# A change to a kernel

A Trainium2 kernel in raw Bass. Each change is traced through the code before it is run; then its result is given, and at the end why.

## The inputs

From the reference program:

~~~python
D_MODEL = 1024
BATCH = 1
SEQ = 512
DEPTH = 2
DEC_BATCH = 8
DEC_SEQ = 1
PAST_LEN = 2048
PAGE_SIZE = 128
MIX_HALF = D_MODEL // 2
SC_WIDTH = MIX_HALF
SC_K = 3
GLA_HEADS = 4
GLA_DV = MIX_HALF // GLA_HEADS
GLA_DK = GLA_DV // 2
GLA_RANK = 16
GLA_TAU = 16.0
GLA_CHUNK = 16
FOX_HEADS = 8
FOX_HD = MIX_HALF // FOX_HEADS
Q_BLOCK = 128
FOX_BIAS_LO = 3.0
FOX_BIAS_HI = 12.0
CF_WIDTH = MIX_HALF
CF_K = 31
D_FF = ((8 * D_MODEL + 3 * 256 - 1) // (3 * 256)) * 256
DN_ALPHA = (2 * DEPTH) ** 0.25
DN_BETA = (8 * DEPTH) ** -0.25
EPS = 1e-5
AB_SPLITS = (SC_WIDTH, SC_WIDTH, SC_WIDTH, GLA_HEADS * GLA_DK, GLA_HEADS * GLA_DK, GLA_HEADS * GLA_DV, GLA_HEADS * GLA_DV, GLA_RANK)
CD_SPLITS = (FOX_HEADS * FOX_HD, FOX_HEADS * FOX_HD, FOX_HEADS * FOX_HD, FOX_HEADS, CF_WIDTH, CF_WIDTH)
F32 = jnp.float32
kernel_name = 'hybrid_conv_gla_fox_conformer_step'
~~~

The reference program's inputs, by name, type and shape:

~~~text
x_prompt: float32 [1, 512, 1024]
x_sample: float32 [8, 1, 1024]
state_conv_a: float32 [8, 2, 512]
state_gla: float32 [8, 4, 64, 128]
cache_k: float32 [160, 128, 8, 64]
cache_v: float32 [160, 128, 8, 64]
cache_logf: float32 [160, 128, 8]
state_conv_d: float32 [8, 30, 512]
page_table: int32 [8, 16]
ab_w_in: float32 [1024, 3088]
ab_conv_w: float32 [3, 512]
gla_w_gate2: float32 [16, 256]
gla_b_gate: float32 [256]
gla_norm_g: float32 [128]
ab_w_out: float32 [1024, 1024]
cd_w_in: float32 [1024, 2568]
fox_b_f: float32 [8]
cf_conv_w: float32 [31, 512]
cf_conv_b: float32 [512]
cf_ln_g: float32 [512]
cf_ln_b: float32 [512]
cd_w_out: float32 [1024, 1024]
ffn_w_in: float32 [2, 1024, 5632]
ffn_w_out: float32 [2, 2816, 1024]
ln_g: float32 [2, 2, 1024]
ln_b: float32 [2, 2, 1024]
~~~

## The kernel

This version passes the check below. Parts that the changes do not touch are left out, as marked.

~~~python
from contextlib import ExitStack
import numpy as np
import concourse.bass as bass
from concourse import mybir
F32 = mybir.dt.float32
F32R = mybir.dt.float32r
BF16 = mybir.dt.bfloat16
I32 = mybir.dt.int32
ALU = mybir.AluOpType
ACT = mybir.ActivationFunctionType
AX = mybir.AxisListType.X
P = 128
D = 1024
KD = D // P
TP = 512
TS = 8
T = TP + TS
HT = T // 2
NB = 8
PAGES = 16
PHYS = 160
# ... lines 22 to 28 left out
LEVELS = 7
CF_TAPS = 31
# ... lines 31 to 33 left out
TILES_CD = 20
AB_V, AB_Q, AB_K, AB_G, AB_CG, AB_HV, AB_BG = 0, 4, 6, 8, 12, 16, 20
CD_Q, CD_K, CD_V, CD_GATE, CD_A = 0, 4, 8, 12, 16
# ... lines 37 to 46 left out
def bass_hybrid_step(nc, A, O):
    with ExitStack() as ctx:
        base = (nc.sbuf_base + 31) // 32 * 32
        def at(name, shape, offset, dt=F32):
            return nc.alloc_sbuf_tensor_at(name, shape, dt, offset=base + offset)
        def sem(name):
            return ctx.enter_context(nc.semaphore(name))
        TB = T * 4
        x = at("x", [P, KD, T], 0)
        o_xs = KD * TB
# ... lines 57 to 66 left out
        small = [o_s]
        def keep(name, shape, dt=F32):
            n = int(np.prod(shape[1:])) * (2 if dt == BF16 else 4)
            t = at(name, shape, small[0], dt)
            small[0] += (n + 31) // 32 * 32
            return t
        par = keep("par", [P, PARAM_COLS])
        con = keep("con", [P, CONST_COLS])
        imask = keep("imask", [P, IMASK_COLS], I32)
        table = keep("table", [1, NB * PAGES], I32)
        ident_b = keep("ident_b", [P, P], BF16)
        causal_b = keep("causal_b", [P, P], BF16)
        rstd = keep("rstd", [P, T])
# ... lines 80 to 85 stand in the diff
        small_d = keep("small_d", [P, 64])
        tiny = keep("tiny", [P, 16])
        zeros = keep("zeros", [P, P])
        eps_c = keep("eps_c", [P, 1])
        assert base + small[0] <= nc.sbuf_usable_end, (base + small[0], nc.sbuf_usable_end)
        def par_of(name, w):
            return par[:, PARAM_AT[name]:PARAM_AT[name] + w]
        ident = con[:, 0:128]
        ones = con[:, 128:256]
        later = con[:, 256:384]
        scan_on = con[:, 384:896]
# ... lines 97 to 102 stand in the diff
        assert base + small[0] <= nc.sbuf_usable_end, (base + small[0], nc.sbuf_usable_end)
        pj = at("pj", [P, TILES_AB, T], o_z)
        o_g = o_z + TILES_AB * TB
# ... lines 106 to 122 left out
        vsam = at("vsam", [NB, 512], o_xs + 24640)
        assert 28800 + 4160 <= 2 * KD * TB
        pj2 = at("pj2", [P, TILES_CD, T], o_z)
        U_PAD = CF_TAPS - 1
        upad = at("upad", [P, 4, U_PAD + TP], o_z + CD_A * TB)
# ... lines 128 to 135 stand in the diff
        ext_d = at("ext_d", [P, 4, TS, 31], o_k + 32768 + 8448)
        prod_d = at("prod_d", [P, 4, TS, 31], o_k + 32768 + 8448 + 3968)
        assert TILES_CD * TB + 384 + 32768 + 8448 + 7936 <= zone
        vtok2 = at("vtok2", [P, GC, 512], o_xs)
        prob = at("prob", [P, 2, 512], o_xs + 8192)
        prob_t = at("prob_t", [P, 2, 512], o_xs + 12288)
        q_st = at("q_st", [P, 512], o_xs + 16384)
        v_st = at("v_st", [P, GC, P], o_xs + 18432)
        grow = at("grow", [P, 512], o_xs + 20480)
# ... lines 145 to 151 stand in the diff
        state_in = sem("state_in")
        conv_d_in = sem("conv_d_in")
        w_landed = [sem(f"w_landed{i}") for i in range(RAW)]
# ... lines 155 to 159 left out
        acc_free = [sem(f"acc_free{i}") for i in range(2)]
        dve_own = sem("dve_own")
        act_own = sem("act_own")
        pool_own = sem("pool_own")
        setup = sem("setup")
# ... lines 165 to 179 left out
        logf_sent = sem("logf_sent")
        r_sum, r_copied, z_sum, z_pre, z_log, log_a = (sem(n) for n in ("r_sum", "r_copied", "z_sum", "z_pre", "z_log", "log_a"))
        v_turned, v_tok = sem("v_turned"), sem("v_tok")
# ... lines 183 to 185 left out
        kv_sum, state_c, o_sum, o_copied = (sem(n) for n in ("kv_sum", "state_c", "o_sum", "o_copied"))
        sam_decay, vsam_turned, vsam_copied, vb_sum, vb_used, sam_state, sam_o = (
            sem(n) for n in ("sam_decay", "vsam_turned", "vsam_copied", "vb_sum", "vb_used", "sam_state", "sam_o"))
# ... lines 189 to 196 stand in the diff
        page_in = [sem(f"page_in{i}") for i in range(4)]
        lf_in = sem("lf_in")
        pages_free = sem("pages_free")
        s_ready_all, m_turned, m_diag, m_cast, s_shifted, p_all, l_part, l_sum, pv_all, self_cast = (
            sem(n) for n in ("s_ready_all", "m_turned", "m_diag", "m_cast", "s_shifted", "p_all", "l_part", "l_sum", "pv_all", "self_cast"))
        d_sig, d_u, d_biased, d_silu, y_cd = (sem(n) for n in ("d_sig", "d_u", "d_biased", "d_silu", "y_cd"))
        block = ctx.enter_context(nc.Block())
        PH = {}
# ... lines 205 to 214 left out
        def _(sp):
            for c in range(2):
                sp.dma_start(x[:, 4 * c:4 * c + 4, :], A["xt"][:, 4 * c:4 * c + 4, :]).then_inc(x_in, 16)
            sp.dma_start(par[:], A["params"]).then_inc(par_in, 16)
            sp.dma_start(con[:], A["consts"]).then_inc(par_in, 16)
            def weights(name, i, first=False):
                s, _, _, _ = PH[name]
                b = BLOCKS.get(name, KD)
                for j in range(RAW):
                    if not first:
                        sp.wait_ge(w_rest, s + 4 * i + j + 1 - RAW)
                    src = A["w_" + name][bass.ds(4 * i + j, 1)].rearrange("o p n -> p (o n)")
                    sp.dma_start(raw[:, j, 0:b * P], src).then_inc(w_landed[j], 16)
            weights("ab_in", 0, first=True)
            sp.dma_start(imask[:], A["imask"]).then_inc(state_in, 16)
            sp.dma_start(table[:], A["table"]).then_inc(state_in, 16)
            sp.dma_start(conv_a_state[:], A["conv_a_state"]).then_inc(state_in, 16)
            sp.dma_start(gla_s0[:], A["gla_state"]).then_inc(state_in, 16)
            with sp.Fori(1, 6) as i:
                weights("ab_in", i)
            with sp.Fori(0, 2) as i:
                weights("ab_out", i)
            sp.wait_ge(state_in, 64)
# ... lines 238 to 264 stand in the diff
            with sp.Fori(0, 4) as i:
                weights("f1_out", i)
            sp.wait_ge(ln_out, 4 * KD + 4)
            sp.dma_start(O["y"], x[:]).then_inc(y_sent, 16)
            sp.wait_ge(y_sent, 16)
            sp.wait_ge(out_sent, 16 * OUT_CD)
        @block.scalar
        def _(act):
            own = [0]
            def link(ins):
                own[0] += 1
                ins.then_inc(act_own, 1)
                act.wait_ge(act_own, own[0])
            act.wait_ge(par_in, 32)
            nc.scalar.activation(ident_b[:], ident, ACT.Copy)
# ... lines 280 to 285 stand in the diff
                nc.scalar.activation(wh[:, j % SPLIT, 0:b * P], raw[:, j, 0:b * P], ACT.Copy).then_inc(w_rounded, 1)
            def next_rounded(name, i, j, last):
                s, slots, _, _ = PH[name]
# ... lines 289 to 296 left out
            def product(name, tile):
                n = PH[name][1] // 4
                if n > 1:
                    with act.Fori(0, n - 1) as i:
                        for j in range(4):
                            next_rounded(name, i, j, False)
                            tile(i, j)
                for j in range(4):
                    next_rounded(name, n - 1, j, True)
                    tile(n - 1, j)
            def nothing(i, j):
                pass
            def split_rows(src, k, done):
                nc.scalar.activation(xh[:, k, :], src, ACT.Copy).then_inc(x_hi, 1)
# ... lines 311 to 350 left out
            for t in range(2):
                last = nc.scalar.activation(halves(zpre[:, t, :]), ps[:, 4 + 2 * t:6 + 2 * t, 0:HT], ACT.Identity,
# ... lines 353 to 358 left out
            for c in range(GC):
                last = nc.scalar.activation(vtok[:, c, :], ps[:, c, :], ACT.Copy)
            last.then_inc(v_tok, 1)
            act.wait_ge(vsam_turned, 1)
            act.wait_ge(log_a, 1)
            nc.scalar.activation(vsam[:], ps[0:NB, 7, :], ACT.Copy).then_inc(vsam_copied, 1)
# ... lines 365 to 372 left out
            for c in range(GC):
                last = nc.scalar.activation(kwtok[:, c, :], ps[:, 4 + c // 2, 256 * (c % 2):256 * (c % 2) + 256], ACT.Copy)
            last.then_inc(kw_tok, 1)
            for c in range(GC):
                act.wait_ge(o_sum, c + 1)
                nc.scalar.activation(gla_o[:, :, P * c:P * c + P].rearrange("p (a c) t -> p c a t", c=2),
                                     ps[:, 2 * (c % 2):2 * (c % 2) + 2, 0:256].rearrange("p c (a t) -> p c a t", a=2),
                                     ACT.Copy).then_inc(o_copied, 1)
# ... lines 381 to 391 left out
            product("ab_out", nothing)
            act.wait_ge(out_sent, 16 * OUT_AB)
            normal_rows(0, 0)
            split_x(0)
            product("f0_in", gate_up("f0_in"))
# ... lines 397 to 409 stand in the diff
            last.then_inc(v_tok, 1)
            act.wait_ge(acc_free[1], PH["cd_in"][2] // 2 + 10 + 1)
            act.wait_ge(acc_free[0], PH["cd_in"][2] // 2 + 10 + 1)
            nc.scalar.activation(pj2[:, CD_GATE:CD_GATE + 4, :], pj2[:, CD_GATE:CD_GATE + 4, :], ACT.Sigmoid).then_inc(d_sig, 1)
# ... lines 414 to 420 left out
            def pt_copy(hp, u):
# ... lines 422 to 425 left out
                nc.scalar.activation(prob_t[:, u % 2, 0:P * (tt + 1)], ps[:, 2 + u % 2, 0:P * (tt + 1)], ACT.Copy)\
                    .then_inc(pt_copied, 1)
            with act.Fori(0, 4) as hp:
                exps(hp, 0)
                for u in range(8):
# ... lines 431 to 436 stand in the diff
            act.wait_ge(s_shifted, 1)
            nc.scalar.activation(s_all[:], s_all[:], ACT.Exp).then_inc(p_all, 1)
            act.wait_ge(d_u, 1)
            for k in range(4):
                nc.scalar.activation(pj2[:, CD_GATE + k, :], pj2[:, CD_GATE + k, :], ACT.Identity,
# ... lines 442 to 455 left out
        def _(pool):
            def rest(n, j, b):
                pool.wait_ge(w_rounded, n + 1)
                nc.gpsimd.tensor_tensor(wl[:, j % SPLIT, 0:b * P], raw[:, j, 0:b * P],
                                        wh[:, j % SPLIT, 0:b * P].bitcast(F32), ALU.subtract).then_inc(w_rest, 1)
# ... lines 461 to 469 left out
            def product(name, tile=None):
                n = PH[name][1] // 4
                with pool.Fori(0, n - 1) as i:
                    for j in range(4):
                        next_rest(name, i, j, False)
                        if tile:
                            tile(i, j)
                for j in range(4):
                    next_rest(name, n - 1, j, True)
                    if tile:
                        tile(n - 1, j)
            def hidden(name):
                m0 = 0 if name == "f0_in" else 22
                def tile(i, j):
                    if j % 2 == 1:
                        m = i * 2 + j // 2
                        pool.wait_ge(hid_hi, m0 + m + 1)
                        nc.gpsimd.tensor_tensor(hl[:, bass.ds(m, 1), :].rearrange("p o n -> p (o n)"), hid_t[:],
                                                hh[:, bass.ds(m, 1), :].rearrange("p o n -> p (o n)").bitcast(F32),
                                                ALU.subtract).then_inc(hid_split, 1)
                return tile
            nc.gpsimd.memset(zeros[:], 0.0)
            nc.gpsimd.memset(eps_c[:], EPS).then_inc(setup, 1)
# ... lines 493 to 496 left out
            pool.dma_start(O["conv_a_p"], pj[:, AB_CG:AB_CG + 4, TP - 2:TP]).then_inc(out_sent, 16)
            pool.dma_start(O["conv_a_s"], conv_a_state[:]).then_inc(out_sent, 16)
            pool.wait_ge(state_c, GC)
            pool.dma_start(O["gla_p"], gla_s[:, GC - 1]).then_inc(out_sent, 16)
            pool.wait_ge(sam_state, 1)
            pool.dma_start(O["gla_s"], gla_s0[:]).then_inc(out_sent, 16)
            product("ab_out")
            product("f0_in", hidden("f0_in"))
            product("f0_out")
            product("cd_in")
            pool.wait_ge(acc_free[1], PH["cd_in"][2] // 2 + 10 + 1)
            pool.wait_ge(acc_free[0], PH["cd_in"][2] // 2 + 10 + 1)
# ... lines 509 to 515 stand in the diff
            product("cd_out")
            product("f1_in", hidden("f1_in"))
            product("f1_out")
        @block.tensor
        def _(pe):
            pe.sem_inc(slot_used, SPLIT)
            pe.sem_inc(p_turned, 2)
            pe.sem_inc(pv_done, 2)
            pe.sem_inc(pages_free, 4)
# ... lines 525 to 530 left out
            def product(name):
                s, slots, t, _ = PH[name]
                def body(i):
                    for j in range(4):
                        n = s + i * 4 + j
                        pe.wait_ge(w_rest, n + 1)
                        if name in BLOCKS:
                            par2, tile, first, lastk = j // 2, t // 2 + i, j % 2 == 0, j % 2 == 1
                            if first:
                                pe.wait_ge(acc_free[par2], tile + 1)
                            out = [ps[:, 2 * par2 + h, 0:HT] for h in range(2)]
                            for k in range(HALF_KF):
                                kk = k + (0 if first else HALF_KF)
                                mm = three(out, j % 2, kk, k, hh, hl, first and k == 0, lastk and k == HALF_KF - 1)
                            mm.then_inc(slot_used, 1)
                        else:
                            pe.wait_ge(acc_free[j % 2], t // 2 + i * 2 + j // 2 + 1)
                            out = [ps[:, 2 * (j % 2) + h, 0:HT] for h in range(2)]
                            for k in range(KD):
                                mm = three(out, j % 2, k, k, xh, xl, k == 0, k == KD - 1)
                            mm.then_inc(slot_used, 1)
                with pe.Fori(0, slots // 4) as i:
                    body(i)
# ... lines 554 to 611 left out
            for part in range(2):
                pe.wait_ge(lv_kept, LEVELS - 1 + part)
                for u in range(8):
                    c, hp, r0 = u // 2, u % 2, 64 * part
                    b0 = (4 + 2 * ((LEVELS + part) % 2)) + (u % 8) // 4
# ... lines 617 to 681 left out
            mm.then_inc(f_sum, 1)
            pe.wait_ge(x_split, 4 * KD)
            product("cd_in")
            pe.wait_ge(acc_free[0], PH["cd_in"][2] // 2 + 10 + 1)
            pe.wait_ge(acc_free[1], PH["cd_in"][2] // 2 + 10 + 1)
# ... lines 687 to 690 left out
            pe.wait_ge(later_in, 1)
# ... lines 692 to 697 left out
            mm.then_inc(later_sum, 1)
            pe.wait_ge(self_in, 1)
            nc.tensor.matmul(ps[0:1, 5, 0:64], ones[:, 0:1], small_a[:], start=True, stop=True).then_inc(self_sum, 1)
            def scores(hp, u):
                n = hp * 8 + u
                h2, tt = u // 4, u % 4
                r0, w = 64 * h2, P * (tt + 1)
                pe.wait_ge(exp_done, n + 1)
                out = ps[:, u % 2, 0:w]
# ... lines 707 to 717 stand in the diff
                    h2, tt = u // 4, u % 4
# ... lines 719 to 724 stand in the diff
                        mm = nc.tensor.transpose(ps[:, 2 + u % 2, P * c:P * c + P], prob[:, u % 2, P * c:P * c + P], ident)
                    mm.then_inc(p_turned, 1)
                    pe.wait_ge(pt_copied, n + 3)
                    if u == 0:
                        pe.wait_ge(o_evac, hp)
                    for c in range(tt + 1):
# ... lines 731 to 748 stand in the diff
            nc.tensor.matmul(ps[:, 6, 0:64], ones[0:64, :], small_b[0:64, :], start=True, stop=True).then_inc(m_cast, 1)
            pe.wait_ge(l_part, 1)
# ... lines 751 to 767 stand in the diff
            column_sums(3, x_rows, KD)
            pe.wait_ge(x_split, 6 * KD)
            product("f1_in")
            pe.wait_ge(hid_split, 44)
            product("f1_out")
            column_sums(4, x_rows, KD)
        @block.vector
        def _(dve):
            own = [0]
            V = nc.vector
            def link(ins):
                own[0] += 1
                ins.then_inc(dve_own, 1)
                dve.wait_ge(dve_own, own[0])
            dve.sem_inc(acc_free[0], 1)
            dve.sem_inc(acc_free[1], 1)
            def acc(j):
                return ps[:, 2 * (j % 2):2 * (j % 2) + 2, 0:HT]
            def copy_tiles(name, dst):
                s, _, _, tiles = PH[name]
                with dve.Fori(0, tiles // 2) as i:
                    for j in range(2):
                        dve.wait_ge(slot_used, i * 2 + (SPLIT + s + j + 1))
                        V.tensor_copy(dst[:, bass.ds(i * 2 + j, 1), :].rearrange("p o (h n) -> p (o h) n", h=2), acc(j))\
                            .then_inc(acc_free[j], 1)
            def residual_tiles(name):
                s, slots, t, tiles = PH[name]
                for m in range(tiles):
                    dve.wait_ge(slot_used, SPLIT + s + (m + 1) * slots // tiles)
                    V.scalar_tensor_tensor(out=halves(x[:, m, :]), in0=halves(x[:, m, :]), scalar=ALPHA, in1=acc(m),
                                           op0=ALU.mult, op1=ALU.add).then_inc(acc_free[m % 2], 1)
                dve.wait_ge(acc_free[0], (t + tiles) // 2 + 1)
                dve.wait_ge(acc_free[1], (t + tiles) // 2 + 1)
                dve.sem_inc(ln_in, tiles)
            def rest_rows(src, lo):
                for k in range(KD):
                    dve.wait_ge(x_hi, lo + k + 1)
                    V.tensor_tensor(xl[:, k, :], src(k), xh[:, k, :].bitcast(F32), ALU.subtract).then_inc(x_split, 1)
            def normalise(idx, src, n):
                dve.wait_ge(ln_sum, idx + 1)
                for k in range(n):
                    V.scalar_tensor_tensor(out=halves(src(k)), in0=ps[:, 4:6, 0:HT], scalar=-1.0 / (P * n),
                                           in1=halves(src(k)), op0=ALU.mult, op1=ALU.add).then_inc(ln_centered, 1)
# ... lines 811 to 842 left out
            for t in range(2):
                last = V.tensor_tensor_scan(gcum[:, t, :], scan_on, loga[:, t, 0:TP], 0.0, ALU.mult, ALU.add)
# ... lines 845 to 898 left out
            for c in range(GC):
# ... lines 900 to 902 left out
                for hp in range(2):
                    for h2 in range(2):
                        r = slice(64 * h2, 64 * h2 + 64)
                        src = ps[r, 4 + c, 256 * hp + P * h2:256 * hp + P * h2 + P]
                        if c == 0:
                            last = V.tensor_copy(gla_s[r, 0, hp, :], src)
                        else:
                            last = V.scalar_tensor_tensor(out=gla_s[r, c, hp, :], in0=gla_s[r, c - 1, hp, :],
# ... lines 911 to 914 left out
            for b in range(NB):
                dve.wait_ge(vb_sum, b // 4 + 1)
                for h2 in range(2):
                    r = slice(64 * h2, 64 * h2 + 64)
                    last = V.tensor_tensor(gla_kv[r, b], ps[r, 4 + b % 4, :].rearrange("p (a c v) -> p a c v", a=2, c=2)[:, :, h2, :],
                                           pj[r, AB_K:AB_K + 2, TP + b:TP + b + 1].to_broadcast([64, 2, P]), ALU.mult)
                if b == 3:
                    last.then_inc(vb_used, 1)
# ... lines 923 to 925 left out
            V.tensor_tensor(gla_s0[:], gla_s0[:], gla_kv[:], ALU.add).then_inc(sam_state, 1)
            U, Y = AB_CG, AB_HV
            link(V.tensor_tensor(pj[:, U:U + 4, :], pj[:, U:U + 4, :], pj[:, Y:Y + 4, :], ALU.mult))
            wa = par_of("conv_a", 12).rearrange("p (t j) -> p t j", j=3)
            for t in range(4):
                last = V.tensor_scalar(pj[:, Y + t, :], pj[:, U + t, :], wa[:, t, 2:3], None, ALU.mult)
            link(last)
            for s in (1, 2):
                for t in range(4):
                    V.scalar_tensor_tensor(out=pj[:, Y + t, s:TP], in0=pj[:, U + t, 0:TP - s], scalar=wa[:, t, 2 - s:3 - s],
                                           in1=pj[:, Y + t, s:TP], op0=ALU.mult, op1=ALU.add)
                    last = V.scalar_tensor_tensor(out=pj[:, Y + t, TP:T], in0=conv_a_state[:, t, :, 2 - s], scalar=wa[:, t, 2 - s:3 - s],
# ... lines 938 to 940 left out
            V.tensor_copy(conv_a_state[:, :, :, 1], pj[:, U:U + 4, TP:T]).then_inc(conv_a_ready, 1)
# ... lines 942 to 950 left out
            V.tensor_tensor(gla_o[:], gla_o[:], pj[:, AB_G:AB_G + 4, :], ALU.mult).then_inc(y_ab, 1)
            rest_rows(lambda k: pj[:, AB_HV + k, :] if k < 4 else gla_o[:, k - 4, :], KD)
            residual_tiles("ab_out")
            normalise(0, x_rows, KD)
            rest_rows(x_rows, 2 * KD)
            hidden("f0_in")
# ... lines 957 to 985 stand in the diff
            dve.wait_ge(lf_in, 16 * PAGES * NB)
            lfp = lf_pages[:].rearrange("p g b h -> p g (b h)")
            V.memset(lf_later[:, PAGES - 1, :], 0.0)
            link(V.tensor_copy(lf_later[:, PAGES - 2, :], lfp[:, PAGES - 1, :]))
# ... lines 990 to 998 stand in the diff
                last = V.tensor_scalar(qblk[r, :, :, h2], pj2[r, CD_Q:CD_Q + 4, TP:T], 64 ** -0.5, None, ALU.mult)
            link(last)
            V.tensor_tensor(small_a[:].rearrange("p (a b c) -> p a b c", a=4, b=NB), qblk[:],
                            pj2[:, CD_K:CD_K + 4, TP:T][:, :, :, None].to_broadcast([P, 4, NB, 2]), ALU.mult).then_inc(self_in, 1)
            link(V.memset(s_all[:, :, :, PAGES], NEG))
            dve.wait_ge(self_sum, 1)
            V.tensor_copy(s_all[0:1, :, :, PAGES].rearrange("p b (a c) -> p b a c", a=4),
                          ps[0:1, 5, 0:64].rearrange("p (a b c) -> p b a c", a=4, b=NB)).then_inc(s_ready_all, 1)
            dve.wait_ge(d_sig, 1)
            U = CD_GATE
# ... lines 1009 to 1016 stand in the diff
                dve.wait_ge(s_ready, hp * 8 + u + 1)
                V.tensor_reduce(tiny[:, u % 2:u % 2 + 1], ps[:, u % 2, 0:P * (tt + 1)], AX, ALU.max, negate=True).then_inc(neg_max, 1)
            o0 = own[0]
            with dve.Fori(0, 4) as hp:
                dve.wait_ge(pv_done, hp * 8 + 2)
                V.tensor_scalar(q_st[:], pj2[:, bass.ds(hp, 1), 0:TP].rearrange("p o n -> p (o n)"), 64 ** -0.5, None, ALU.mult)
                V.tensor_copy(k_st[:], pj2[:, bass.ds(hp + CD_K, 1), 0:TP].rearrange("p o n -> p (o n)"))
                V.tensor_copy(v_st[:], vtok2[:, :, bass.ds(hp * P, P)])
# ... lines 1025 to 1030 stand in the diff
                    if u < 7:
                        unit_max(hp, u + 1)
                    dve.wait_ge(exp_done, hp * 8 + u + 3)
                    V.reciprocal(tiny[:, 4 + u % 2:5 + u % 2], tiny[:, 2 + u % 2:3 + u % 2]).then_inc(dve_own, 1)
# ... lines 1035 to 1063 stand in the diff
            dve.wait_ge(m_turned, 2)
            link(V.tensor_reduce(small_c[0:64, 0:1], ps[0:64, 5, 0:P], AX, ALU.max))
            V.tensor_scalar(small_b[0:64, :], ident[0:64, 0:64], small_c[0:64, 0:1], None, ALU.mult).then_inc(m_diag, 1)
            dve.wait_ge(m_cast, 1)
            V.tensor_tensor(sa, sa, ps[:, 6, 0:64][:, :, None].to_broadcast([P, 64, PAGES + 1]), ALU.subtract).then_inc(s_shifted, 1)
            dve.wait_ge(p_all, 1)
# ... lines 1070 to 1090 stand in the diff
            rest_rows(lambda k: pj2[:, k if k < 4 else CD_GATE + k - 4, :], 4 * KD)
            residual_tiles("cd_out")
            normalise(3, x_rows, KD)
            rest_rows(x_rows, 5 * KD)
# ... lines 1095 to 1113 left out
def _constants():
    c = np.zeros((P, CONST_COLS), np.float32)
    i = np.arange(P)
    c[:, 0:128] = np.eye(P)
    c[:, 128:256] = 1.0
    c[:, 256:384] = i[:, None] > i[None, :]
# ... lines 1120 to 1125 stand in the diff
        half = P >> (l + 1)
        t = i[(i % (2 * half)) >= half]
        s = i[:, None]
        m[:, 64 * l:64 * l + 64] = (s // (2 * half) == t // (2 * half)) & (s % (2 * half) < half)
    m[:, 64 * LEVELS:] = np.eye(P)
    return c, m
def kernel(x_prompt, x_sample, state_conv_a, state_gla, cache_k, cache_v, cache_logf, state_conv_d, page_table,
# ... lines 1133 to 1186 left out
    A, O, feed = {}, {}, {}
    for name, a in arrays.items():
        a = np.ascontiguousarray(a)
        feed[f"in_{name}"] = a
        A[name] = nc.dram_tensor(f"in_{name}", a.shape, _mybir.dt.from_np(a.dtype), kind="ExternalInput").ap()
    for name, shape in _OUTS.items():
        O[name] = nc.dram_tensor(f"out_{name}", shape, F32, kind="ExternalOutput").ap()
# ... lines 1194 to 1198 left out
    y, kt, vt, lf = rows(o["y"]), rows(o["kt"]), rows(o["vt"]), o["logf"].T
# ... lines 1200 to 1210 left out
~~~

## The check

Each version is built for the chip and then run in the instruction-level simulator with its race detector on. The run must end, and the outputs must be finite and agree with the reference within bounds. A version can fail by a data race, a semaphore race, a deadlock, NaN or inf, wrong values, a read of memory that it has not written, or a refusal by the build. The simulator fills memory that was never written with NaN and refuses most reads of bytes that still belong to an earlier tile.

## Change 1, to the kernel above

~~~diff
--- before.py
+++ after.py
@@ -80,6 +80,7 @@
         conv_a_state = keep("conv_a_state", [P, 4, TS, 2])
         lf_pages = keep("lf_pages", [P, PAGES, NB, 8])
         qblk = keep("qblk", [P, 4, NB, 2])
+        q_wide = keep("q_wide", [P, 2, 4 * 34])
         small_a = keep("small_a", [P, 64])
         small_b = keep("small_b", [P, 64])
         small_c = keep("small_c", [P, 64])
@@ -97,6 +98,7 @@
         pick = con[:, 896:904]
         hh = at("hh", [P, KF, T], o_z, F32R)
         hl = at("hl", [P, KF, T], o_z + KF * TB, F32R)
+        o_gate_t = small[0]
         gate_t = keep("gate_t", [P, T])
         hid_t = keep("hid_t", [P, T])
         squares = at("squares", [P, KD, T], o_z)
@@ -128,8 +130,10 @@
         o_k = o_z + TILES_CD * TB + 384
         assert 4 * (U_PAD + TP) * 4 <= 4 * TB + 384
         pages = at("pages", [P, 4, 4, 512], o_k)
-        lf_later = at("lf_later", [P, PAGES, 64], o_k)
-        frow = [at(f"frow{i}", [40, T], o_k + 4096 + i * TB) for i in range(6)]
+        o_d = o_k + 32768
+        lf_later = at("lf_later", [P, PAGES, 64], o_d)
+        frow = [at(f"frow{i}", [40, T], o) for i, o in enumerate((o_gate_t, o_gate_t + TB, o_d + 8448, o_d + 8448 + TB,
+                                                                  o_d + 8448 + 2 * TB))]
         squares_d = at("squares_d", [P, 4, T], o_k)
         s_all = at("s_all", [P, NB, 8, PAGES + 1], o_k + 32768)
         decay = at("decay", [P, NB, 8, PAGES], o_k + 32768 + 4352)
@@ -145,7 +149,10 @@
         hrow = at("hrow", [P, 512], o_xs + 22528)
         hsel = at("hsel", [P, 2, 512], o_xs + 24576)
         k_st = at("k_st", [P, 512], o_xs + 28672)
-        assert 28672 + 2048 <= 2 * KD * TB
+        score_rows = at("score_rows", [P, 512], o_xs + 30720)
+        assert 30720 + 2048 <= 2 * KD * TB
+        p_blocks = at("p_blocks", [P, 2, PAGES, 32], o_xs + 8192)
+        v_rows = at("v_rows", [P, 2, 512], o_xs + 12288)
         ps = ctx.enter_context(nc.psum_tensor("ps", [P, 8, 512], F32))
         x_in = sem("x_in")
         par_in = sem("par_in")
@@ -189,8 +196,9 @@
         rms_squared, rms_sum, rms_eps, rms_std, g_silu, y_ab = (
             sem(n) for n in ("rms_squared", "rms_sum", "rms_eps", "rms_std", "g_silu", "y_ab"))
         conv_a_ready = sem("conv_a_ready")
-        f_sum, f_pre, f_log, f_done, later_in, later_sum, decay_ready = (
-            sem(n) for n in ("f_sum", "f_pre", "f_log", "f_done", "later_in", "later_sum", "decay_ready"))
+        f_sum, f_pre, f_log, f_done, later_in, later_sum, decay_ready, rows_used, q_staged, ks_copied, kt_done, p_staged, v_masked = (
+            sem(n) for n in ("f_sum", "f_pre", "f_log", "f_done", "later_in", "later_sum", "decay_ready", "rows_used", "q_staged", "ks_copied",
+                          "kt_done", "p_staged", "v_masked"))
         fox_staged, s_ready, neg_max, exp_done, p_ready, p_turned, pt_copied, pv_done, o_evac = (
             sem(n) for n in ("fox_staged", "s_ready", "neg_max", "exp_done", "p_ready", "p_turned", "pt_copied", "pv_done", "o_evac"))
         self_in, self_sum = sem("self_in"), sem("self_sum")
@@ -238,27 +246,41 @@
             with sp.Fori(0, NB) as i:
                 weights("f0_in", i)
                 for g in range(PAGES):
-                    page = sp.value_load(table[0:1, bass.ds(i * PAGES + g, 1)], min_val=0, max_val=PHYS - 1)
+                    if g % 8 == 0:
+                        ids = nc.values_load_multi_w_load_instructions(
+                            table[0:1, bass.ds(i * PAGES + g, 8)], engines=(mybir.EngineType.SP,),
+                            min_val=0, max_val=PHYS - 1)[1]
                     sp.dma_start(lf_pages[:, g, bass.ds(i, 1), :].rearrange("p o h -> p (o h)"),
-                                 A["cache_logf"][bass.ds(page, 1)].rearrange("o p h -> p (o h)")).then_inc(lf_in, 16)
+                                 A["cache_logf"][bass.ds(ids[g % 8], 1)].rearrange("o p h -> p (o h)")).then_inc(lf_in, 16)
             with sp.Fori(NB, 11) as i:
                 weights("f0_in", i)
             with sp.Fori(0, 4) as i:
                 weights("f0_out", i)
-            with sp.Fori(0, 5) as i:
+            with sp.Fori(0, 4) as i:
                 weights("cd_in", i)
+            def page_ids(at_):
+                return nc.values_load_multi_w_load_instructions(
+                    table[0:1, bass.ds(at_, 8)], engines=(mybir.EngineType.SP,), min_val=0, max_val=PHYS - 1)[1]
+            def load_pages(cache, used, b):
+                for s in range(4):
+                    if s % 2 == 0:
+                        ids = page_ids(b * PAGES + 4 * s)
+                    sp.wait_ge(pages_free, b * 4 + (used + s + 1))
+                    for g in range(4):
+                        sp.dma_start(pages[:, s, g, :], cache[bass.ds(ids[4 * (s % 2) + g], 1)].rearrange("o p n -> p (o n)"))\
+                          .then_inc(page_in[s], 16)
+            def key_pages(b0, b1):
+                with sp.Fori(b0, b1) as b:
+                    load_pages(A["cache_kt"], 0, b)
+            key_pages(0, 1)
+            weights("cd_in", 4)
             weights("cd_out", 0)
-            sp.wait_ge(decay_ready, 1)
+            key_pages(1, NB)
+            sp.wait_ge(rows_used, 1)
             sp.wait_ge(logf_sent, 16)
             sp.dma_start(ext_d[:, :, :, 0:CF_TAPS - 1], A["conv_d_state"]).then_inc(conv_d_in, 16)
-            for which, cache in enumerate((A["cache_kt"], A["cache_v"])):
-                with sp.Fori(0, NB) as b:
-                    for s in range(4):
-                        sp.wait_ge(pages_free, 32 * which + b * 4 + s + 1)
-                        for g in range(4):
-                            page = sp.value_load(table[0:1, bass.ds(b * PAGES + 4 * s + g, 1)], min_val=0, max_val=PHYS - 1)
-                            sp.dma_start(pages[:, s, g, :], cache[bass.ds(page, 1)].rearrange("o p n -> p (o n)"))\
-                              .then_inc(page_in[s], 16)
+            with sp.Fori(0, NB) as b:
+                load_pages(A["cache_v"], 32, b)
             weights("cd_out", 1)
             with sp.Fori(0, 11) as i:
                 weights("f1_in", i)
@@ -280,6 +302,7 @@
             nc.scalar.activation(causal_b[:], con[:, 904:1032], ACT.Copy).then_inc(setup, 1)
             act.sem_inc(exp_done, 2)
             act.sem_inc(pt_copied, 2)
+            act.sem_inc(ks_copied, 2)
             def rounded(i4, n, j, b):
                 act.wait_ge(w_landed[j], i4)
                 act.wait_ge(slot_used, n + 1)
@@ -397,13 +420,13 @@
             product("f0_out", nothing)
             normal_rows(1, 1)
             split_x(KD)
-            product("cd_in", nothing)
             act.wait_ge(f_sum, 1)
             link(nc.scalar.activation(halves(frow[0][:]), ps[0:40, 4:6, 0:HT], ACT.Identity,
                                       bias=par[0:40, PARAM_AT["b_f"]:PARAM_AT["b_f"] + 1]))
             link(nc.scalar.activation(frow[1][:], frow[0][:], ACT.Abs))
             link(nc.scalar.activation(frow[1][:], frow[1][:], ACT.Exp, scale=-1.0))
             nc.scalar.activation(frow[2][:], frow[1][:], ACT.Ln, bias=1.0).then_inc(f_log, 1)
+            product("cd_in", nothing)
             act.wait_ge(v_turned, 2)
             for c in range(GC):
                 last = nc.scalar.activation(vtok2[:, c, :], ps[:, c, :], ACT.Copy)
@@ -431,6 +454,10 @@
                     if u < 7:
                         exps(hp, u + 1)
                     pt_copy(hp, u)
+                    if u % 4 == 3:
+                        act.wait_ge(pages_free, hp * 8 + (u + 5))
+                        act.wait_ge(kt_done, hp * 2 + u // 4)
+                        nc.scalar.activation(score_rows[:], ps[:, 5 + 2 * (u // 4), :], ACT.Copy).then_inc(ks_copied, 1)
                 act.wait_ge(pv_done, hp * 8 + 10)
                 nc.scalar.activation(pj2[:, bass.ds(hp, 1), 0:TP].rearrange("p o n -> p (o n)"), ps[:, 4, :], ACT.Copy)\
                     .then_inc(o_evac, 1)
@@ -509,7 +536,7 @@
             pool.dma_start(O["kt"], pj2[:, CD_K:CD_K + 4, :]).then_inc(out_sent, 16)
             pool.dma_start(O["vt"], pj2[:, CD_V:CD_V + 4, :]).then_inc(out_sent, 16)
             pool.wait_ge(f_done, 1)
-            pool.dma_start(O["logf"], frow[3][0:8, :]).then_inc(logf_sent, 16)
+            pool.dma_start(O["logf"], frow[2][0:8, :]).then_inc(logf_sent, 16)
             pool.wait_ge(d_u, 1)
             pool.dma_start(O["conv_d_p"], upad[:, :, TP:TP + CF_TAPS - 1]).then_inc(out_sent, 16)
             pool.dma_start(O["conv_d_s"], ext_d[:, :, :, 1:CF_TAPS]).then_inc(out_sent, 16)
@@ -707,11 +734,23 @@
                 nc.tensor.matmul(out, q_st[r0:r0 + 64, P * tt:P * tt + P], k_st[r0:r0 + 64, 0:w], start=True, stop=False)
                 nc.tensor.matmul(out, grow[:, P * tt:P * tt + P], hsel[:, h2, 0:w], start=False, stop=False)
                 nc.tensor.matmul(ps[:, u % 2, P * tt:w], ident_b[:], causal_b[:], start=False, stop=True).then_inc(s_ready, 1)
+            def key_slot(hp, u):
+                two, s = u // 4, u % 4
+                if s == 0:
+                    pe.wait_ge(q_staged, hp * 2 + (two + 1))
+                    pe.wait_ge(ks_copied, hp * 2 + (two + 1))
+                pe.wait_ge(page_in[s], hp * 128 + (64 * two + 64))
+                for pair in range(4):
+                    for g in range(4):
+                        mm = nc.tensor.matmul(ps[32 * g:32 * g + 32, 5 + 2 * two, P * s:P * s + P],
+                                              q_wide[:, two, 32 * pair:32 * pair + 32], pages[:, s, g, P * pair:P * pair + P],
+                                              start=pair == 0, stop=pair == 3)
+                mm.then_inc(pages_free, 1)
+            pe.wait_ge(v_tok, 2)
+            pe.wait_ge(setup, 2)
+            pe.wait_ge(s_ready_all, 1)
             with pe.Fori(0, 4) as hp:
                 pe.wait_ge(fox_staged, hp + 1)
-                if True:
-                    pe.wait_ge(v_tok, 2)
-                    pe.wait_ge(setup, 2)
                 scores(hp, 0)
                 for u in range(8):
                     n = hp * 8 + u
@@ -719,6 +758,7 @@
                     r0 = 64 * h2
                     if u < 7:
                         scores(hp, u + 1)
+                    key_slot(hp, u)
                     pe.wait_ge(p_ready, n + 1)
                     pe.wait_ge(pt_copied, n + 1)
                     for c in range(tt + 1):
@@ -731,18 +771,12 @@
                         mm = nc.tensor.matmul(ps[r0:r0 + 64, 4, P * tt:P * tt + P], v_st[:, c, r0:r0 + 64],
                                               prob_t[:, u % 2, P * c:P * c + P], start=c == 0, stop=c == tt)
                     mm.then_inc(pv_done, 1)
-            pe.wait_ge(s_ready_all, 1)
-            pe.wait_ge(o_evac, 4)
-            with pe.Fori(0, NB) as b:
-                for s in range(4):
-                    pe.wait_ge(page_in[s], b * 64 + 64)
-                    for g in range(4):
-                        for hp in range(4):
-                            a = 32 * hp + 2 * (4 * s + g)
-                            mm = nc.tensor.matmul(ps[:, bass.ds(b, 1), a:a + 2].rearrange("p o n -> p (o n)"),
-                                                  pages[:, s, g, P * hp:P * hp + P],
-                                                  qblk[:, hp, bass.ds(b, 1), :].rearrange("p o n -> p (o n)"), start=True, stop=True)
-                    mm.then_inc(pages_free, 1)
+                    if u % 4 == 3:
+                        pe.wait_ge(ks_copied, hp * 2 + (u // 4 + 3))
+                        pe.wait_ge(s_ready_all, hp * 2 + (u // 4 + 1))
+                        for s in range(4):
+                            mm = nc.tensor.transpose(ps[:, 6, P * s:P * s + P], score_rows[:, P * s:P * s + P], ident)
+                        mm.then_inc(kt_done, 1)
             pe.wait_ge(m_turned, 1)
             nc.tensor.transpose(ps[0:64, 5, 0:P], small_a[:], ident).then_inc(m_turned, 1)
             pe.wait_ge(m_diag, 1)
@@ -751,17 +785,21 @@
             nc.tensor.matmul(ps[:, 7, 0:64], ones, small_c[:], start=True, stop=True).then_inc(l_sum, 1)
             nc.tensor.matmul(ps[:, 6, 64:128], ones[0:1, :], s_all[0:1, :, :, PAGES].rearrange("p b h -> p (b h)"),
                              start=True, stop=True).then_inc(self_cast, 1)
-            nc.tensor.matmul(ps[:, 0, 0:64], zeros[:], zeros[:, 0:64], start=True, stop=False, skip_group_check=True)
-            with pe.Fori(0, NB) as b:
-                for s in range(4):
-                    pe.wait_ge(page_in[s], b * 64 + 64 * 9)
-                    for g in range(4):
-                        for hp in range(4):
-                            mm = nc.tensor.matmul(ps[:, 0, bass.ds(b * 8 + 2 * hp, 2)], pages[:, s, g, P * hp:P * hp + P],
-                                                  s_all[:, bass.ds(b, 1), 2 * hp:2 * hp + 2, 4 * s + g].rearrange("p o n -> p (o n)"),
-                                                  start=False, stop=False, skip_group_check=True)
-                    mm.then_inc(pages_free, 1)
-            nc.tensor.matmul(ps[:, 0, 0:64], zeros[:], zeros[:, 0:64], start=False, stop=True, skip_group_check=True).then_inc(pv_all, 1)
+            pe.wait_ge(o_evac, 4)
+            with pe.Fori(0, NB // 2) as i:
+                for two in range(2):
+                    pe.wait_ge(p_staged, i * 2 + (two + 1))
+                    for s in range(4):
+                        pe.wait_ge(page_in[s], i * 128 + (64 * two + 64 * 9))
+                        for g in range(4):
+                            mm = nc.tensor.matmul(ps[32 * g:32 * g + 32, 4 + two, :], p_blocks[:, two, 4 * s + g, :],
+                                                  pages[:, s, g, :], start=s == 0, stop=s == 3)
+                        mm.then_inc(pages_free, 1)
+                    pe.wait_ge(v_masked, i * 2 + (two + 1))
+                    for pair in range(4):
+                        mm = nc.tensor.matmul(ps[:, 0, bass.ds(i * 8 + (4 * two + pair), 1)], v_rows[:, two, P * pair:P * pair + P],
+                                              ones[:, 0:1], start=True, stop=True)
+                    mm.then_inc(pv_all, 1)
             column_sums(D_LN, lambda k: pj2[:, CD_GATE + k, :], 4)
             pe.wait_ge(x_split, 5 * KD)
             product("cd_out")
@@ -957,29 +995,16 @@
             residual_tiles("f0_out")
             normalise(1, x_rows, KD)
             rest_rows(x_rows, 3 * KD)
-            copy_tiles("cd_in", pj2)
-            a0 = PH["cd_in"][2] // 2 + 10 + 1
-            dve.wait_ge(acc_free[0], a0)
-            dve.wait_ge(acc_free[1], a0)
-            z, e, ln1, lf, t4, t5 = (frow[i][:] for i in range(6))
+            z, e, lf, t4, t5 = (frow[i][:] for i in range(5))
             dve.wait_ge(f_log, 1)
             link(V.tensor_scalar(t4, e, 1.0, None, ALU.add))
             link(V.scalar_tensor_tensor(out=t5, in0=t4, scalar=-1.0, in1=e, op0=ALU.add, op1=ALU.subtract))
             link(V.reciprocal(t4, t4))
             link(V.tensor_tensor(t5, t5, t4, ALU.mult))
-            link(V.tensor_tensor(t5, t5, ln1, ALU.subtract))
+            link(V.tensor_tensor(t5, t5, lf, ALU.subtract))
             link(V.scalar_tensor_tensor(out=lf, in0=z, scalar=0.0, in1=t5, op0=ALU.min, op1=ALU.add))
             dve.sem_inc(f_done, 1)
-            V.memset(hrow[:], 0.0)
-            V.memset(grow[:], 0.0)
-            link(V.memset(hsel[:], 0.0))
-            V.memset(hrow[0:8, :], 1.0)
-            V.memset(grow[32:40, :], 1.0)
-            V.memset(t4[:, 0:TP], 1.0)
             link(V.memset(small_b[:], 0.0))
-            link(V.tensor_tensor_scan(t5[:, 0:TP], t4[:, 0:TP], lf[:, 0:TP], 0.0, ALU.mult, ALU.add))
-            V.tensor_copy(grow[0:8, :], t5[0:8, 0:TP])
-            link(V.tensor_scalar(hrow[32:40, :], t5[32:40, 0:TP], -1.0, None, ALU.mult))
             link(V.tensor_tensor(small_b[0:8, :].rearrange("p (b h) -> p b h", h=8),
                                  lf[0:8, TP:T][:, :, None].to_broadcast([8, NB, 8]),
                                  ident[0:8, None, 0:8].to_broadcast([8, NB, 8]), ALU.mult))
@@ -990,9 +1015,24 @@
             for g in range(PAGES - 3, -1, -1):
                 link(V.tensor_tensor(lf_later[:, g, :], lf_later[:, g + 1, :], lfp[:, g + 1, :], ALU.add))
             dve.sem_inc(later_in, 1)
+            copy_tiles("cd_in", pj2)
+            a0 = PH["cd_in"][2] // 2 + 10 + 1
+            dve.wait_ge(acc_free[0], a0)
+            dve.wait_ge(acc_free[1], a0)
+            V.memset(hrow[:], 0.0)
+            V.memset(grow[:], 0.0)
+            link(V.memset(hsel[:], 0.0))
+            V.memset(hrow[0:8, :], 1.0)
+            V.memset(grow[32:40, :], 1.0)
+            link(V.memset(t4[:, 0:TP], 1.0))
+            link(V.tensor_tensor_scan(t5[:, 0:TP], t4[:, 0:TP], lf[:, 0:TP], 0.0, ALU.mult, ALU.add))
+            V.tensor_copy(grow[0:8, :], t5[0:8, 0:TP])
+            V.tensor_scalar(hrow[32:40, :], t5[32:40, 0:TP], -1.0, None, ALU.mult).then_inc(rows_used, 1)
+            dve.wait_ge(rows_used, 1)
             dve.wait_ge(later_sum, 1)
             V.tensor_copy(decay[:].rearrange("p b h g -> p g (b h)"),
                           ps[:, 6:8, :].rearrange("p k (g n) -> p (k g) n", g=8)).then_inc(decay_ready, 1)
+            V.memset(q_wide[:], 0.0)
             link(V.memset(qblk[:], 0.0))
             for h2 in range(2):
                 r = slice(64 * h2, 64 * h2 + 64)
@@ -1009,8 +1049,6 @@
             link(V.tensor_tensor(pj2[:, U:U + 4, :], pj2[:, U:U + 4, :], pj2[:, CD_A:CD_A + 4, :], ALU.mult))
             V.memset(upad[:, :, 0:U_PAD], 0.0)
             V.tensor_copy(upad[:, :, U_PAD:U_PAD + TP], pj2[:, U:U + 4, 0:TP])
-            dve.wait_ge(conv_d_in, 16)
-            link(V.tensor_copy(ext_d[:, :, :, CF_TAPS - 1], pj2[:, U:U + 4, TP:T]))
             dve.wait_ge(v_tok, 2)
             def unit_max(hp, u):
                 tt = u % 4
@@ -1025,6 +1063,10 @@
                 for h2 in range(2):
                     last = V.tensor_scalar(hsel[:, h2, :], hrow[:], pick[:, bass.ds(hp * 2 + h2, 1)], None, ALU.mult)
                 last.then_inc(fox_staged, 1)
+                for two in range(2):
+                    dve.wait_ge(pages_free, hp * 8 + 4 * two)
+                    V.tensor_copy(q_wide[:, two, :].rearrange("p (a c) -> p a c", c=34)[:, :, 0:2],
+                                  qblk[:, :, bass.ds(hp * 2 + two, 1), :].rearrange("p a o c -> p a (o c)")).then_inc(q_staged, 1)
                 unit_max(hp, 0)
                 for u in range(8):
                     tt = u % 4
@@ -1035,29 +1077,13 @@
                     dve.wait_ge(dve_own, hp * 8 + (o0 + u + 1))
                     V.tensor_scalar(prob[:, u % 2, 0:P * (tt + 1)], prob[:, u % 2, 0:P * (tt + 1)],
                                     tiny[:, 4 + u % 2:5 + u % 2], None, ALU.mult).then_inc(p_ready, 1)
+                    if u % 4 == 3:
+                        dve.wait_ge(kt_done, hp * 2 + (u // 4 + 1))
+                        b = bass.ds(hp * 2 + u // 4, 1)
+                        V.tensor_tensor(s_all[:, b, :, 0:PAGES].rearrange("p o h (s g) -> p (o h) s g", s=4),
+                                        ps[:, 6, :].rearrange("p (s g c) -> p c s g", s=4, g=4)[:, 0:8],
+                                        decay[:, b].rearrange("p o h (s g) -> p (o h) s g", s=4), ALU.add).then_inc(s_ready_all, 1)
             own[0] += 32
-            wd = par_of("conv_d", 4 * CF_TAPS).rearrange("p (t j) -> p t j", j=CF_TAPS)
-            V.tensor_tensor(prod_d[:], ext_d[:], wd[:, :, None, :].to_broadcast([P, 4, TS, CF_TAPS]), ALU.mult)
-            for t in range(4):
-                last = V.tensor_scalar(pj2[:, U + t, 0:TP], upad[:, t, 0:TP], wd[:, t, 0:1], None, ALU.mult)
-            link(last)
-            V.tensor_reduce(pj2[:, U:U + 4, TP:T], prod_d[:], AX, ALU.add)
-            o1 = own[0]
-            def taps(j, o):
-                for t in range(4):
-                    V.scalar_tensor_tensor(out=pj2[:, U + t, 0:TP], in0=upad[:, t, bass.ds(j, TP)], scalar=wd[:, t, bass.ds(j, 1)],
-                                           in1=pj2[:, U + t, 0:TP], op0=ALU.mult, op1=ALU.add).then_inc(dve_own, 1)
-                    if t == 3:
-                        dve.wait_ge(dve_own, o)
-            TAPS_K = 3
-            with dve.Fori(0, NB) as b:
-                for q in range(TAPS_K):
-                    taps(b * TAPS_K + (1 + q), b * 4 * TAPS_K + (o1 + 4 * q + 4))
-                dve.wait_ge(pages_free, b * 4 + 8)
-                V.tensor_tensor(s_all[:, bass.ds(b, 1), :, 0:PAGES].rearrange("p o (a c) g -> p (o a) c g", a=4),
-                                ps[:, bass.ds(b, 1), 0:P].rearrange("p o (a g c) -> p (o a) c g", a=4, c=2),
-                                decay[:, bass.ds(b, 1)].rearrange("p o (a c) g -> p (o a) c g", a=4), ALU.add).then_inc(s_ready_all, 1)
-            own[0] += NB * 4 * TAPS_K
             dve.wait_ge(s_ready_all, NB + 1)
             sa = s_all[:].rearrange("p b h g -> p (b h) g")
             V.tensor_reduce(small_a[:], sa, AX, ALU.max).then_inc(m_turned, 1)
@@ -1070,21 +1096,58 @@
             V.tensor_reduce(small_c[:], sa, AX, ALU.add).then_inc(l_part, 1)
             dve.wait_ge(l_sum, 1)
             link(V.reciprocal(small_d[:], ps[:, 7, 0:64]))
+            wd = par_of("conv_d", 4 * CF_TAPS).rearrange("p (t j) -> p t j", j=CF_TAPS)
+            dve.wait_ge(conv_d_in, 16)
+            link(V.tensor_copy(ext_d[:, :, :, CF_TAPS - 1], pj2[:, U:U + 4, TP:T]))
+            link(V.tensor_tensor(prod_d[:], ext_d[:], wd[:, :, None, :].to_broadcast([P, 4, TS, CF_TAPS]), ALU.mult))
+            V.tensor_reduce(pj2[:, U:U + 4, TP:T], prod_d[:], AX, ALU.add)
+            for t in range(4):
+                last = V.tensor_scalar(pj2[:, U + t, 0:TP], upad[:, t, 0:TP], wd[:, t, 0:1], None, ALU.mult)
+            link(last)
+            V.memset(p_blocks[:], 0.0)
             o1 = own[0]
-            j0 = 1 + NB * TAPS_K
-            with dve.Fori(0, CF_TAPS - j0) as i:
-                taps(i + j0, i * 4 + (o1 + 4))
-            own[0] += 4 * (CF_TAPS - j0)
+            def tap(j, o):
+                for t in range(4):
+                    V.scalar_tensor_tensor(out=pj2[:, U + t, 0:TP], in0=upad[:, t, bass.ds(j, TP)], scalar=wd[:, t, bass.ds(j, 1)],
+                                           in1=pj2[:, U + t, 0:TP], op0=ALU.mult, op1=ALU.add).then_inc(dve_own, 1)
+                dve.wait_ge(dve_own, o)
+            BODY = 7
+            AFTER = CF_TAPS - 1 - BODY * NB // 2
+            def stage_p(b, two, free):
+                dve.wait_ge(pages_free, free)
+                V.tensor_copy(p_blocks[:, two, :, 0:8], s_all[:, b, :, 0:PAGES].rearrange("p o h g -> p g (o h)")).then_inc(p_staged, 1)
+            dve.wait_ge(o_evac, 4)
+            with dve.Fori(0, NB // 2) as i:
+                for two in range(2):
+                    stage_p(bass.ds(i * 2 + two, 1), two, i * 8 + (4 * two + 32))
+                for two in range(2):
+                    k0 = 3 * two
+                    for q in range(3 + two):
+                        tap(i * BODY + (1 + k0 + q), i * (4 * BODY) + (o1 + 4 * (k0 + q + 1)))
+                    dve.wait_ge(pages_free, i * 8 + (4 * two + 40))
+                    if two == 0:
+                        dve.wait_ge(pv_all, i * 2)
+                    else:
+                        dve.wait_ge(pv_all, i * 2)
+                    V.tensor_tensor(v_rows[:, two, :].rearrange("p (h d) -> p h d", h=8),
+                                    ps[:, 4 + two, :].rearrange("p (h d) -> p h d", h=8),
+                                    pick[:, :, None].to_broadcast([P, 8, 64]), ALU.mult).then_inc(v_masked, 1)
+            own[0] += 4 * BODY * NB // 2
+            o1 = own[0]
+            for q in range(AFTER):
+                tap(1 + BODY * NB // 2 + q, o1 + 4 * q + 4)
+            own[0] += 4 * AFTER
             dve.sem_inc(d_u, 1)
             dve.wait_ge(self_cast, 1)
-            dve.wait_ge(pv_all, 1)
+            dve.wait_ge(pv_all, NB)
             for h2 in range(2):
                 r = slice(64 * h2, 64 * h2 + 64)
                 def of(ap):
                     return ap.rearrange("p (b a c) -> p a b c", b=NB, a=4)[:, :, :, h2]
+                past = ps[r, 0, 0:32].rearrange("p (b a) -> p a b", a=4)
                 acc_o = small_a[r, 0:32].rearrange("p (a b) -> p a b", a=4)
                 link(V.tensor_tensor(acc_o, of(ps[r, 6, 64:128]), pj2[r, CD_V:CD_V + 4, TP:T], ALU.mult))
-                link(V.tensor_tensor(acc_o, acc_o, of(ps[r, 0, 0:64]), ALU.add))
+                link(V.tensor_tensor(acc_o, acc_o, past, ALU.add))
                 last = V.tensor_tensor(pj2[r, CD_Q:CD_Q + 4, TP:T], acc_o, of(small_d[r, :]), ALU.mult)
             last.then_inc(y_cd, 1)
             normalise(D_LN, lambda k: pj2[:, CD_GATE + k, :], 4)
@@ -1120,6 +1183,8 @@
     c[:, 384:896] = np.arange(TP) % P != 0
     c[0:8, 896:904] = np.eye(8)
     c[32:40, 896:904] = np.eye(8)
+    c[64:72, 896:904] = np.eye(8)
+    c[96:104, 896:904] = np.eye(8)
     c[:, 904:1032] = np.where(i[None, :] > i[:, None], NEG, 0.0)
     m = np.zeros((P, IMASK_COLS), np.int32)
     for l in range(LEVELS):
~~~

### Trace

1. The hunks in order.
- `q_wide` [P,2,136] is added: 1088 bytes per partition.
- `frow` shrinks from six rows to five: two over `gate_t` and `hid_t`, three at `o_d + 8448`. `lf_later` moves to `o_d`.
- `score_rows`, `p_blocks` and `v_rows` are placed at `o_xs`. New semaphores are `rows_used`, `q_staged`, `ks_copied`, `kt_done`, `p_staged` and `v_masked`.
- SP loads eight page ids at a time and key page batch 0 before `cd_in` block 4. The `ext_d` load moves after the key pages.
- ACT runs the log-forget chain before `cd_in` and copies banks 5 and 7 into `score_rows`.
- Pool sends `frow[2]`.
- PE computes key scores inside the attention loop into banks 5/7 and transposes into bank 6. Values go to banks 4/5, then bank 0.
- DVE reorders the log work, stages `q_wide` and `p_blocks`, masks `v_rows`, and moves the taps.
- `pick` gains rows 64:72 and 96:104.

2. Overlays. TB = 520*4 = 2080, so o_k = o_z + 41984 and `pages` covers 41984 to 74752. With KF = 22 (`HALF_KF` and the 22/44 hidden counts agree), `hh` and `hl` cover 0 to 91520. Can key batch 0 overwrite `hl` before `f0_out` has read it? `pages_free` starts at 4, so its wait protects nothing here. SP has first passed `w_rest, s + 4 * i + j + 1 - RAW` for cd_in i=3, j=3. The `raw` and `w_landed` indexing by j = 0..3 implies RAW = 4, giving s+12. Slot s+11 was rounded only after `slot_used` reached s+12, so PE had used at least s+12-SPLIT slots. With the `j % SPLIT` indexing, SPLIT at most 4 leaves eight cd_in slots used, all after `f0_out`. Closed.

3. `lf_later` takes o_d+0 to 4096 and `s_all` +0 to 4352. `s_all` is first written after `dve.wait_ge(later_sum, 1)`, when PE has read `lf_later`. `decay` starts at 4352, past it. `frow[2..4]` take 8448 to 14688, over `ext_d` and `prod_d`. SP waits `rows_used` and `logf_sent` before loading `ext_d`; `rows_used` rises after the last reads of t4, t5 and lf. `gate_t` is 2080 bytes, a multiple of 32, so `o_gate_t + TB` is exactly `hid_t`; their f0 users finish before `f_sum`.

4. Log arithmetic. ACT writes ln into `frow[2]`, now also `lf`. DVE computes t5 = t5 - lf, linked, and only then writes lf from z and t5. The alias holds, and Pool sends the right row. Does the earlier wait close a cycle? `f_sum` precedes PE's `product("cd_in")`, and `lf_in` was issued during `f0_in`. Neither printed dependency needs the new later work.

5. Query layout. Query pair a sits at columns 34a and 34a+1. Window 32p..32p+31 contains pair p at local columns 2p and 2p+1. The next pair begins at local 2p+34 and the previous one ends at local 2p-33, both outside. So row 32g+h holds head h of page 4s+g. Four 32-column outputs start at partitions 0, 32, 64 and 96, which the Trainium skill on TensorE allows. Each quadrant has one open accumulation group; a later s clears bits but not finished columns, as its PSUM page states.

6. Key counts. After slot (hp,u), `pages_free` = 4+8hp+u+1. ACT waits `hp*8+(u+5)`: equal. SP reloads slot s at 4b+s+1, equal to the end of batch b-1. Page arrivals are 64, 128, and 512 for batch 7; PE waits `hp*128 + 64*two + 64`. `q_wide[two]` is rewritten at 8hp+4two, exactly after its previous four slots. `ks_copied` starts at 2; PE waits 2hp+two+1 before refilling a bank and 2hp+two+3 before transposing. ACT waits `kt_done` 2hp+two before overwriting `score_rows`. For bank 6, PE waits `s_ready_all` 2hp+two+1: one self-score plus all earlier DVE reads.

7. Can the loop stall at u=3? DVE issues `unit_max(hp,4)`, then `p_ready`, then waits `kt_done` 1. PE has issued `scores(hp,4)` and slot 3, transposes `prob`, waits for ACT's copy, does PV, waits `ks_copied` 3, and transposes. ACT performs exps(4), `pt_copy`, then the score copy. Every dependency is already issued. At u=7 `pv_done` likewise comes before the transpose; middle trips hp=1,2 shift all counts uniformly.

8. Transposed bank 6 holds column 128s+32g+h. The read `(s g c) -> p c s g` with `[:, 0:8]` gives heads by pages, matching `s_all` and `decay`. Eight increments plus the self one meet `NB + 1`.

9. Space in `o_xs`. `score_rows` ends at 32768, within 33280. `p_blocks` replaces `prob` after DVE has passed PE's `l_sum`; `v_rows` replaces `prob_t` and follows `o_evac, 4`. `memset(p_blocks)` is unlinked before the first `tensor_copy` into part of it. Could the zeros land last, or reach PE late? The Trainium skill calls the DVE queue strict FIFO and says a next op waits for the pipe to empty, but warns that this does not make same-engine reads after writes safe. Here DVE only writes twice. PE reads after `p_staged`, raised by the later copy. The skill does not say how a checker judges two such writes; this remains the residual risk.

10. Values. For i=0, staging waits 32 and 36, and masking waits 40 and 44; batch b's slots end at 40+4b. For i=3 they are 56/60 and 64/68. SP's value wait 33+4b+s matches. `p_blocks[two]` reuse at 32+8i+4two follows its previous read. Reusing `v_rows[two]` needs `pv_all` 2i-1 or 2i; both branches wait 2i, and PE can reach 2i without this trip's mask. PE refills bank 4+two only after the old `v_masked`. `p_staged` orders the new weights.

11. Output. Rows 32g+h keep only head h through the four `pick` identities; other rows multiply finite values by zero. The ones product sums g into column 4b+pair, which `(b a) -> p a b` reads. The extra `pick` rows do not alter `hsel`, because `hrow` is zero there.

12. Taps. Each body does 3+4 = 7, so four bodies cover 1..28, and AFTER = 2 covers 29 and 30. `dve_own` grows 28 per trip, 112 in all, then 8. `prod_d` is linked before its reduction, and `conv_d_in` now follows the key loop, so SP can reach it. The id loads index 8(s//2), and `ids[4*(s%2)+g]` restores page 4s+g. The small growth against the SBUF limit cannot be totalled here.

13. No printed count or overlay breaks. The riskiest new access is the early load of `pages` over `hl`, closed by `sp.wait_ge(w_rest, ...)` inside `weights("cd_in", i)`. The unlinked `p_blocks` writes and the unseen SBUF total keep some doubt. The forecast is a pass.

Verdict before the run: it passes the check (chance of passing: 75 in 100).

### Result

The version failed with a data race.

~~~text
RaceCondition: Single-core race (core 0)
WRITE(p_blocks_120) without proper synchronization with prior op WRITE(p_blocks_120) which is DVE instruction #448, but this WRITE is only synchronized with DVE instructions through #447.
Prior Instruction I-6452 : DVE Memset wait:S[dve_own]>=81 out=[dt.float32@p_blocks_120_set:[[1024, 128], [1, 1024]]] mode=Const constant=0 
Current Instruction I-6464 : DVE TensorCopy out=[dt.float32@p_blocks_120_set:[[1024, 128], [32, 16], [1, 8]]] in=[dt.float32@s_all_106_set:R[DVE_tmp_6471][[1088, 128], [1, 16], [17, 8]]]  update:S[p_staged]++1
~~~

## Trying a fix

Step 9 found it: DVE Memset #448, over all 1024 elements per partition of `p_blocks`, overlaps the first `stage_p` TensorCopy, synchronized only through #447. The `pages_free` and `o_evac` waits do not follow that memset. It needs `link`, placed before `o1 = own[0]` so that the tap counts include it.

~~~diff
--- before.py
+++ after.py
@@ -1105,5 +1105,5 @@
                 last = V.tensor_scalar(pj2[:, U + t, 0:TP], upad[:, t, 0:TP], wd[:, t, 0:1], None, ALU.mult)
             link(last)
-            V.memset(p_blocks[:], 0.0)
+            link(V.memset(p_blocks[:], 0.0))
             o1 = own[0]
             def tap(j, o):
~~~

The memset now raises `dve_own` and DVE waits for it before any copy into either half. Later copies already follow PE's reads through `pages_free`, and `q_wide` is covered by the linked `qblk` memset. The added count enters `o1`, so every tap wait moves with it; no space or wait cycle is added. A race in the value loop that this one hid remains the main doubt. Chance of passing: 85 in 100.

The patched version passed the check.

The run confirms that `link` orders the memset before the copies. It shows nothing beyond the check, and the patched version was not run on a chip. The patch cures the fault and keeps the whole change; DVE only waits for the memset before going on. One sentence in the cause is wrong as worded, "waits do not follow that memset": both waits stand after it, but the increments they count do not depend on it.

## Why change 1 failed

Two overlapping writes from DVE need a wait that covers the first one's completion, or an explicit drain, between them; program order is not enough. The rule comes from the message. Before the change nothing needed it here: PE read `s_all` directly and `p_blocks` did not exist.

Whether a chip would be harmed is unclear: the Trainium skill's VectorE page has the next op wait for the pipe to empty, yet an op that is not held starts earlier, and it measures stale reads, not two writes.

The trace in hindsight. Step 9 reached the exact pair, then set it aside with "Here DVE only writes twice", assuming that queue order might be enough for two writes, and left it as residual risk.

The printed code pointed the other way. `link(V.memset(qblk[:], 0.0))` stands before the `tensor_scalar` that writes parts of `qblk`, and `link(V.memset(hsel[:], 0.0))` before the partial writes of `hrow` and `grow`. These are overlapping writes on DVE, each pair with a completion wait in between. The new `q_wide` memset is covered likewise, by the linked `qblk` memset behind it. The `p_blocks` memset had no linked DVE instruction between it and the first partial write.

Step 13 repeated the doubt but ranked the `pages` overlay as the riskiest access. That overlay likely closes on recount, since RAW and SPLIT stand in left-out lines: the wait `s+12` with SPLIT at most 4 leaves at least eight used `cd_in` slots. The counts in steps 6, 10 and 12 recount correctly, and the patched version passed with them unchanged.

To carry over. When a raw kernel zeroes a buffer on DVE and then writes part of it on DVE, find a completion wait that covers the memset, or an explicit drain, before the first partial write; waits on PE or ACT semaphores do not count unless those increments depend on the memset.
